# A change to a kernel

A Trainium2 kernel in Tile. Each change is traced through the code before it is run; then its result is given, and at the end why.

## The inputs

From the reference program:

~~~python
D_MODEL = 2048
BATCH = 1
SEQ = 256
DEPTH = 1
D_MIX = D_MODEL
D_MLSTM = D_MIX // 2
D_HGRN = D_MIX - D_MLSTM
M_HEADS = 4
M_DV = D_MLSTM // M_HEADS
M_DQK = M_DV // 2
H_HEADS = 8
H_DH = D_HGRN // H_HEADS
CONV_W = 4
CHUNK = 64
D_FF = int(math.ceil(8 * D_MODEL / 3 / 256)) * 256
N_MOD = 6
EPS = 1e-5
DEEPNORM_ALPHA = (2 * DEPTH) ** 0.25
DEEPNORM_BETA = (8 * DEPTH) ** -0.25
IN_COLS = (2 * M_HEADS * M_DQK,
           D_MLSTM,
           D_MLSTM,
           M_HEADS,
           M_HEADS,
           D_HGRN,
           D_HGRN,
           D_HGRN,
           D_HGRN)
D_IN = sum(IN_COLS)
SPLIT_IDX = tuple(int(s) for s in np.cumsum(IN_COLS)[:-1])
kernel_name = "hymba_mlstm_hgrn2_deepnorm_adaln"
_first_inputs = setup_inputs
_narrow_inputs = setup_inputs
~~~

The reference program's inputs, by name, type and shape:

~~~text
x: float32 [1, 256, 2048]
c: float32 [1, 2048]
w_mod: float32 [1, 2048, 12288]
b_mod: float32 [1, 12288]
w_in: float32 [1, 2048, 7176]
conv_w: float32 [1, 4, 1024]
conv_b: float32 [1, 1024]
b_igate: float32 [1, 4]
b_fgate: float32 [1, 4]
mlstm_norm_w: float32 [1, 1024]
hgrn_norm_w: float32 [1, 1024]
lb_logits: float32 [1, 1024]
w_out: float32 [1, 2048, 2048]
ln1_g: float32 [1, 2048]
ln1_b: float32 [1, 2048]
w_gate: float32 [1, 2048, 5632]
w_up: float32 [1, 2048, 5632]
w_down: float32 [1, 5632, 2048]
ln2_g: float32 [1, 2048]
ln2_b: float32 [1, 2048]
~~~

## The kernel

This version passes the check below. Parts that the changes do not touch are left out, as marked.

~~~python
import concourse.bass as bass
from concourse import mybir
F32 = mybir.dt.float32
F32R = mybir.dt.float32r
U8 = mybir.dt.uint8
AF = mybir.ActivationFunctionType
ALU = mybir.AluOpType
P = 128
T = 256
D = 2048
KT = D // P
DFF = 5632
FB = DFF // P
ALPHA = 2.0 ** 0.25
EPS = 1e-5
LEVELS = (2, 4, 8, 16, 32)
SECT = {"fq": 3080, "qk": 0, "i": 5128, "g": 6152, "v": 1024, "o": 2048}
GROUP_TILES = [("fq", 0), ("fq", 1), ("fq", 2), ("fq", 3), ("qk", 0), ("qk", 1), ("g", 0), ("g", 1), ("i", 0), ("i", 1), ("v", 0), ("v", 1)]
LATE = ("o",)
NG = 4
KG = KT // NG
PK = {}
_at = 0
for _n, _w in (("bmod", 96), ("cw", 32), ("cb", 8), ("mn", 8), ("hn", 8), ("lb", 8), ("l1g", 16), ("l1b", 16), ("l2g", 16), ("l2b", 16), ("big", 1), ("bfg", 1), ("c", 16)):
    PK[_n] = (_at, _at + _w)
    _at += _w
NPK = _at
NCST = 576
NMK = 384
PE_SECT = ()
DVE_SECT = ()
RATE = (0.3, 1.5, 1)
CFG = dict(big=12, med=9, wr=5, mr=3, wh=3, wl=3, s5=3, t=4)
def win_plan():
    plan = []
    for k in range(KG):
        for c in range(2):
            plan.append((k, 1, SECT["fq"] + 1024 * c, 1024))
    def four(k0, s, c0):
        if s in "iv":
            plan.extend([(k0, 2, c0, 512), (k0 + 2, 2, c0, 512)])
        else:
            plan.extend([(k0, 4, c0, 256), (k0, 4, c0 + 256, 256)])
    for g in range(NG):
        for s, i in GROUP_TILES[4 if g == 0 else 0 :]:
            four(g * KG, s, SECT[s] + 512 * i)
    for s in LATE:
        for i in range(2):
            for g in range(NG):
                four(g * KG, s, SECT[s] + 512 * i)
    return plan
def build(nc, tc, d):
    from contextlib import ExitStack
    with ExitStack() as ctx:
        cst = ctx.enter_context(tc.tile_pool(name="cst", bufs=1))
        wr = ctx.enter_context(tc.tile_pool(name="wr", bufs=CFG["wr"]))
        wh = ctx.enter_context(tc.tile_pool(name="wh", bufs=CFG["wh"]))
        wl = ctx.enter_context(tc.tile_pool(name="wl", bufs=CFG["wl"]))
        mr = ctx.enter_context(tc.tile_pool(name="mr", bufs=CFG["mr"]))
        big = ctx.enter_context(tc.tile_pool(name="big", bufs=CFG["big"]))
        med = ctx.enter_context(tc.tile_pool(name="med", bufs=CFG["med"]))
        sm = ctx.enter_context(tc.tile_pool(name="sm", bufs=2))
        psp = ctx.enter_context(tc.tile_pool(name="psp", bufs=8, space=bass.MemoryType.PSUM))
        cnt = [0]
        def A(dt=F32, n=2048, name="a"):
            cnt[0] += 1
            return big.tile([P, n], dt, tag="a", name=f"{name}{cnt[0]}")
        def M(n=1024, name="m"):
            cnt[0] += 1
            return med.tile([P, n], F32, tag="m", name=f"{name}{cnt[0]}")
        def ps():
            cnt[0] += 1
            return psp.tile([P, 512], F32, tag="ps", name=f"ps{cnt[0]}")
        def S(n, tag, p=P, bufs=None, dt=F32):
            cnt[0] += 1
            kw = {} if bufs is None else {"bufs": bufs}
            return sm.tile([p, n], dt, tag=tag, name=f"{tag}{cnt[0]}", **kw)
        sets = {AF.Exp: "natural_log_exp_and_others", AF.Ln: "natural_log_exp_and_others", AF.Silu: "silu_and_others", AF.Sigmoid: "sigmoid_and_others"}
        table = {"set": None, "load": None, "used": []}
        order = mybir.DependencyInfo(mybir.DependencyClass.NoSync, mybir.DependencyReason.DATA)
        def use_set(f):
            if table["set"] == sets[f]:
                return
            load = nc.scalar.preload_act_table_set(sets[f]).ins
            for i in table["used"]:
                tc.add_manual_dep(load, i.name, order, reason="table")
            table.update(set=sets[f], load=load, used=[])
        def act(out, in_, f, **kw):
            if f in sets:
                use_set(f)
            i = nc.scalar.activation(out, in_, f, **kw).ins
            if f in sets:
                tc.add_manual_dep(i, table["load"].name, order, reason="table")
                table["used"].append(i)
        tt = nc.vector.tensor_tensor
        ts = nc.vector.tensor_scalar
        stt = nc.vector.scalar_tensor_tensor
        mm = nc.tensor.matmul
        cb = A(name="cb")
        crow = M(name="crow")
        nc.sync.dma_start(crow[0:1], d["c"][:, 0:1024])
        nc.sync.dma_start(crow[64:65], d["c"][:, 1024:2048])
        pk = cst.tile([P, NPK], F32, name="pk")
        nc.sync.dma_start(pk, d["pk"])
        kc = cst.tile([P, NCST], F32, name="kc")
        mk = cst.tile([P, NMK], U8, name="mk")
        def pc(n, i=0, w=1):
            return pk[:, PK[n][0] + i : PK[n][0] + i + w]
        ident = kc[:, 0:128]
        eps = cst.tile([P, 1], F32, name="eps")
        nc.gpsimd.memset(eps, EPS)
        ones = {}
        for n in (128, 256, 768, 2048):
            ones[n] = cst.tile([P, P], F32, name=f"ones{n}")
            nc.gpsimd.memset(ones[n], 1.0 / n)
        one = cst.tile([P, P], F32, name="one1")
        nc.gpsimd.memset(one, 1.0)
        for i in range(4):
            o = ps()
            p0 = 64 * (i // 2)
            mm(o, one[p0 : p0 + 1, :], crow[p0 : p0 + 1, 512 * (i % 2) : 512 * (i % 2) + 512], start=True, stop=True)
            act(cb[:, 512 * i : 512 * i + 512], o, AF.Silu)
        init = cst.tile([P, 96], F32, name="init")
        nc.vector.tensor_copy(init, pc("bmod", 0, 96))
        for s in (1, 2, 4, 5):
            ts(init[:, 16 * s : 16 * s + 16], pc("bmod", 16 * s, 16), 1.0, None, ALU.add)
        ca = cst.tile([P, 16], F32, name="ca")
        act(ca, pc("c", 0, 16), AF.Silu)
        modc = cst.tile([P, 96], F32, name="modc")
        def mod(j):
            a = S(1, "ma", bufs=4)
            for w in range(2):
                t = mr.tile([P, 1024], F32, tag="m", name=f"m{j}_{w}")
                nc.sync.dma_start(t, d["wmod"][2 * j + w])
                i0, o = (init[:, j : j + 1], a) if w == 0 else (a, modc[:, j : j + 1])
                nc.vector.tensor_tensor_reduce(t, t, cb[:, 1024 * w : 1024 * w + 1024], 1.0, i0, ALU.mult, ALU.add, o)
                yield
        def run(gen):
            for _ in gen:
                pass
        def mod_pe(i, s):
            acc = psp.tile([P, 512], F32, tag="ps", name=f"mp{s}")
            for k in range(KT):
                for w in range(2):
                    t = mr.tile([P, 1024], F32, tag="m", name=f"mk{s}_{k}_{w}")
                    nc.sync.dma_start(t, d["wmk"][2 * (KT * i + k) + w])
                    for j in range(4):
                        q = slice(32 * j, 32 * j + 32)
                        mm(acc[q, T * w : T * w + T], ca[:, k : k + 1].broadcast_to([P, 32]), t[:, T * j : T * j + T], start=k == 0 and w == 0, stop=k == KT - 1, tile_position=(0, 32 * j), skip_group_check=True)
                    if k < KT - 1 or w == 0:
                        yield
            row = S(512, "s5", bufs=CFG["s5"])
            act(row, acc, AF.Copy)
            o = ps()
            for j in range(4):
                nc.tensor.transpose(o[:, P * j : P * j + P], row[:, P * j : P * j + P], ident)
            for w in range(2):
                for e in range(2):
                    c = slice(16 * s + 8 * w + e, 16 * s + 8 * w + 8, 2)
                    a = P * (2 * w + e)
                    tt(modc[:, c], o[:, a : a + P : 32], init[:, c], ALU.add)
            yield
        def col(s, k):
            return modc[:, 16 * s + k : 16 * s + k + 1]
        def wtile(src, n=2048, cut=1024):
            for a in range(0, n, cut):
                m = min(cut, n - a)
                cnt[0] += 1
                r = wr.tile([P, 1024], F32, tag="w", name=f"wr{cnt[0]}")
                nc.sync.dma_start(r[:, :m], src[a // cut][:, :m])
                h = wh.tile([P, 1024], F32R, tag="h", name=f"wh{cnt[0]}")
                act(h[:, :m], r[:, :m], AF.Copy)
                l = wl.tile([P, 1024], F32R, tag="l", name=f"wl{cnt[0]}")
                tt(l[:, :m], r[:, :m], h[:, :m].bitcast(F32), ALU.subtract)
                yield h, l
        def split(hi, lo, src):
            act(hi, src, AF.Copy)
            tt(lo, src, hi.bitcast(F32), ALU.subtract)
        def pair(n):
            return [A(F32R, name=f"{n}h{i}") for i in range(2)], [A(F32R, name=f"{n}l{i}") for i in range(2)]
        def kt(tiles, k):
            t = tiles[k // 8]
            return t[:, (k % 8) * T : (k % 8) * T + T]
        def gB(banks, h, l, nk, n, uh, ul, k0, first, last):
            for b in range(n // P):
                o = banks[b // 2][:, (b % 2) * T : (b % 2) * T + T]
                for k in range(nk):
                    wsl = slice(k * n + b * P, k * n + b * P + P)
                    st = first and k == 0 and b % 2 == 0
                    en = last and k == nk - 1
                    mm(o, h[:, wsl], kt(uh, k0 + k), start=st, stop=False, skip_group_check=True)
                    mm(o, h[:, wsl], kt(ul, k0 + k), start=False, stop=False, skip_group_check=True)
                    mm(o, l[:, wsl], kt(uh, k0 + k), start=False, stop=en, skip_group_check=True)
        def gA(banks, h, l, nk, n, uh, ul, k0, first, last):
            for t in range(2):
                o = banks[t][:, :n]
                for k in range(nk):
                    w = slice(k * n, k * n + n)
                    a = kt(uh, k0 + k)[:, t * P : t * P + P]
                    b = kt(ul, k0 + k)[:, t * P : t * P + P]
                    mm(o, a, h[:, w], start=first and k == 0, stop=False, skip_group_check=True)
                    mm(o, a, l[:, w], start=False, stop=False, skip_group_check=True)
                    mm(o, b, h[:, w], start=False, stop=last and k == nk - 1, skip_group_check=True)
        uh, ul = pair("u")
        xt = {}
        def make_u(k):
            u = S(T, "t", bufs=CFG["t"])
            if k % 4 == 0:
                xt["t"] = M(name="xT")
                nc.sync.dma_start(xt["t"], d["x"][k // 4])
            act(u, xt["t"][:, (k % 4) * T : (k % 4) * T + T], AF.Identity, scale=col(1, k), bias=col(0, k))
            split(kt(uh, k), kt(ul, k), u)
        acc = {"q": A(name="q"), "f": A(name="f"), "i": A(name="i"), "g": A(name="g"), "qk": A(name="qk"), "v": A(name="v")}
        def evac(g, s, i, b):
            if s == "fq":
                o = acc["q" if i < 4 else "f"][:, (i % 4) * 512 : (i % 4) * 512 + 512]
            elif s in "iv":
                o = acc[s][:, i[1] * 1024 + i[0] * 512 : i[1] * 1024 + i[0] * 512 + 512]
            else:
                o = acc[s][:, i * 512 : i * 512 + 512]
            if g == 0:
                act(o, b, AF.Copy)
            else:
                tt(o, b, o, ALU.add)
        wi = [0]
        def next_win():
            i = wi[0]
            wi[0] += 1
            return wtile(d["win"][i])
# ... lines 230 to 243 left out
        def four(s, banks, k0, first, last):
            for c, (h, l) in enumerate(next_win()):
                if s in "iv":
                    gA(banks, h, l, 2, 512, uh, ul, k0 + 2 * c, first and c == 0, last and c == 1)
                else:
                    gB(banks[c : c + 1], h, l, 4, 256, uh, ul, k0, first, last)
                yield c
        def group_tile(g, s, i):
            banks = [ps(), ps()]
            for c in four(s, banks, g * KG, True, True):
                if s not in "iv":
                    evac(g, s, 2 * i + c, banks[c])
                yield
            if s in "iv":
                for j in range(2):
                    evac(g, s, (i, j), banks[j])
        def full_k(s, i, out):
            banks = [ps(), ps()]
            for g in range(NG):
                for _ in four(s, banks, g * KG, g == 0, g == NG - 1):
                    yield
            for j, b in enumerate(banks):
                if s == "v":
                    act(out[:, j * 1024 + i * 512 : j * 1024 + i * 512 + 512], b, AF.Copy)
                else:
                    act(out[:, i * 1024 + j * 512 : i * 1024 + j * 512 + 512], b, AF.Copy)
        def kgroup(g):
            todo = []
            if g < NG - 1:
                for k in range((g + 1) * KG, (g + 2) * KG):
                    todo += [mod(16 + k), mod(k), k]
            tiles = GROUP_TILES[4:] if g == 0 else GROUP_TILES
            n, done, total = 0, 0, 5 * KG if todo else 0
            def more(upto):
                nonlocal done
                while done < upto:
                    if isinstance(todo[0], int):
                        make_u(todo.pop(0))
                        done += 1
                    elif next(todo[0], 0) is None:
                        done += 1
                    else:
                        todo.pop(0)
            for s, i in tiles:
                for _ in group_tile(g, s, i):
                    n += 1
                    more(total * n // (2 * len(tiles)))
                    yield s, i
        for g in range(NG - 1):
            run(kgroup(g))
        def v3(t, h=8):
            return t.rearrange("p (h t) -> p h t", h=h)
        lbt = S(32, "lbt", bufs=1)
        lb, lnm = lbt[:, 16:24], lbt[:, 24:32]
        yy = {}
        def lower_bound():
            e, pr = lbt[:, 0:8], lbt[:, 8:16]
            tt(e, pc("lb", 0, 8), pc("lb", 0, 8), ALU.subtract)
            act(e, e, AF.Exp)
            nc.vector.reciprocal(pr, e)
            tt(pr, pr, e, ALU.mult)
            tt(lb, pr, pr, ALU.subtract)
            act(lnm, lb, AF.Ln, scale=-1.0, bias=1.0)
        def hgrn(hf):
            W = 1024
            hs = slice(hf * W, hf * W + W)
            q, f, gg, iv = acc["q"][:, hs], acc["f"][:, hs], acc["g"][:, hs], acc["i"]
            t1 = M(name="t1")
            act(t1, f, AF.Abs)
            act(t1, t1, AF.Exp, scale=-1.0)
            act(t1, t1, AF.Ln, bias=1.0)
            ls = M(name="ls")
            stt(ls, f, 0.0, t1, ALU.min, ALU.subtract)
            t2 = M(name="t2")
            ts(t2, f, -1.0, 80.0, ALU.mult, ALU.min)
            act(t2, t2, AF.Exp)
            for h in range(4):
                sl = slice(h * T, h * T + T)
                act(t2[:, sl], t2[:, sl], AF.Ln, scale=lb[:, 4 * hf + h : 4 * hf + h + 1], bias=1.0)
            yield
            lf = M(name="lf")
            tt(lf, ls, t2, ALU.add)
            b = M(name="b")
            nc.vector.tensor_tensor_scan(b, rm, lf, 0.0, ALU.mult, ALU.add)
            yield
            for h in range(4):
                sl = slice(h * T, h * T + T)
                stt(ls[:, sl], ls[:, sl], lnm[:, 4 * hf + h : 4 * hf + h + 1], f[:, sl], ALU.add, ALU.subtract)
            kb = M(name="kb")
            tt(kb, ls, b, ALU.subtract)
            act(ls, ls, AF.Exp)
            kk = ls
            yield
            act(lf, lf, AF.Exp)
            tt(lf, q, lf, ALU.mult)
            yield
            cm = S(512, "cm", bufs=1)
            def blocks(l, r):
                o = ps()
                for i in range(8):
                    for j in range(2):
                        c = slice(i * P + 64 * j, i * P + 64 * j + 64)
                        mm(o[64 * j : 64 * j + 64, 64 * i : 64 * i + 64], l[:, c], r[:, c], start=True, stop=True, tile_position=(0, 64 * j), skip_group_check=True)
                return o
            def bc(ap):
                return ap.rearrange("p (o t) -> p o t", o=1).broadcast_to([P, 8, 64])
            c3 = cm.rearrange("p (i t) -> p i t", t=64)
            o = blocks(kk, q)
            tt(c3, o.rearrange("p (i t) -> p i t", t=64), bc(kc[:, 128:192]), ALU.mult)
            def merge(o, li):
                nc.vector.copy_predicated(c3, bc(mk[:, 64 * li : 64 * li + 64]), o.rearrange("p (i t) -> p i t", t=64))
            merge(blocks(kk, lf), 0)
            yield
            for li, c in enumerate(LEVELS):
                w = M(name="lv")
                n = W // (2 * c)
                def v(t, two, lo=0, hi=c):
                    return t.rearrange("p (n two c) -> p n two c", two=2, c=c)[:, :, two, lo:hi]
                ref = v(b, 0, c - 1, c).broadcast_to([P, n, c])
                tt(v(w, 0), v(kb, 0), ref, ALU.add)
                tt(v(w, 1), v(b, 1), ref, ALU.subtract)
                act(w, w, AF.Exp)
                tt(v(w, 1), v(w, 1), v(q, 1), ALU.mult)
                merge(blocks(w, w), li + 1)
                if c == 32:
                    AT = [M(768, name="AT") for _ in range(2)]
                    A4 = [t.rearrange("p (h s t) -> p h s t", h=2, s=3) for t in AT]
                    c4 = cm.rearrange("p (g h s t) -> p g h s t", g=2, h=2, s=2)
                    for e in range(2):
                        nc.gpsimd.memset(AT[e], 0.0)
                        for j in range(2):
                            pr = slice(64 * j, 64 * j + 64)
                            act(A4[e][pr, :, 0:3:2, 64 * j : 64 * j + 64], c4[pr, e], AF.Copy)
                yield
            ke = M(name="ke")
            qe = M(name="qe")
            c4 = lambda t: t.rearrange("p (h c t) -> p h c t", h=4, c=4)
            for c in range(3):
                tt(c4(ke)[:, :, c, :], c4(kb)[:, :, c, :], c4(b)[:, :, c, 63:64].broadcast_to([P, 4, 64]), ALU.add)
            act(c4(ke)[:, :, 0:3, :], c4(ke)[:, :, 0:3, :], AF.Exp)
            act(c4(qe)[:, :, 1:4, :], c4(b)[:, :, 1:4, :], AF.Exp)
            e3 = S(8, "eb").rearrange("p (h c) -> p h c", h=4)
            nc.vector.tensor_copy(e3, c4(qe)[:, :, 1:3, 63])
            tt(c4(qe)[:, :, 1:4, :], c4(qe)[:, :, 1:4, :], c4(q)[:, :, 1:4, :], ALU.mult)
            yield
            o = ps()
            for i in range(8):
                a = i * P
                mm(o[0:64, 64 * i : 64 * i + 64], ke[:, a : a + 64], qe[:, a + 64 : a + 128], start=True, stop=True, skip_group_check=True)
            for e in range(2):
                act(A4[e][0:64, :, 0:3:2, 64:128], o[0:64, T * e : T * e + T].rearrange("p (h s t) -> p h s t", h=2, s=2), AF.Copy)
            tt(c4(ke)[:, :, 0, :], c4(ke)[:, :, 0, :], e3[:, :, 0:1].broadcast_to([P, 4, 64]), ALU.mult)
            tt(c4(qe)[:, :, 3, :], c4(qe)[:, :, 3, :], e3[:, :, 1:2].broadcast_to([P, 4, 64]), ALU.mult)
            o = ps()
            for i in range(4):
                a = i * T
                mm(o[:, P * i : P * i + P], ke[:, a : a + P], qe[:, a + P : a + T], start=True, stop=True, skip_group_check=True)
            for e in range(2):
                act(A4[e][:, :, 1, :], o[:, T * e : T * e + T].rearrange("p (h t) -> p h t", h=2), AF.Copy)
            yield
            for hp in range(2):
                o = ps()
                for j in range(2):
                    h = 2 * hp + j
                    vc = (4 * hf + h) * P
                    mm(o[:, j * T : j * T + T], iv[:, vc : vc + P], AT[hp][:, j * 384 : j * 384 + 256], start=j == 0, stop=False, skip_group_check=True)
                    mm(o[:, j * T + P : j * T + T], iv[:, 1024 + vc : 1024 + vc + P], AT[hp][:, j * 384 + 256 : j * 384 + 384], start=False, stop=True, skip_group_check=True)
                sq = S(512, "s5", bufs=CFG["s5"])
                act(sq, o, AF.Square)
                m = ps()
                mm(m, ones[128], sq, start=True, stop=True)
                rs = S(512, "s5", bufs=CFG["s5"])
# ... lines 416 to 423 left out
        def gates():
            raw = M(576, name="wg")
            nc.sync.dma_start(raw, d["wg"])
            h = wh.tile([P, 1024], F32R, tag="h", name="wgh")[:, :576]
            l = wl.tile([P, 1024], F32R, tag="l", name="wgl")[:, :576]
            split(h, l, raw)
            o = ps()
            for k in range(KT):
                w = slice(36 * k, 36 * k + 36)
                mm(o[:36, :T], h[:, w], kt(uh, k), start=k == 0, stop=False, skip_group_check=True)
                mm(o[:36, :T], h[:, w], kt(ul, k), start=False, stop=False, skip_group_check=True)
                mm(o[:36, :T], l[:, w], kt(uh, k), start=False, stop=k == KT - 1, skip_group_check=True)
            r0, r1 = M(name="grow")[:4], M(name="grow")[:4]
            row = lambda i: (r0 if i < 4 else r1)[:, (i % 4) * T : (i % 4) * T + T]
            act(row(0), o[:4, :T], AF.Identity, bias=pc("big")[:4])
            act(row(1), o[32:36, :T], AF.Identity, bias=pc("bfg")[32:36])
            act(row(2), row(1), AF.Abs)
            act(row(2), row(2), AF.Exp, scale=-1.0)
            act(row(2), row(2), AF.Ln, bias=1.0)
            stt(row(1), row(1), 0.0, row(2), ALU.min, ALU.subtract)
            nc.gpsimd.memset(row(3), 1.0)
            nc.vector.tensor_tensor_scan(row(4), row(3), row(1), 0.0, ALU.mult, ALU.add)
            tt(row(0), row(0), row(4), ALU.subtract)
            nc.vector.tensor_tensor_scan(row(5), row(3), row(0), 0.0, ALU.mult, ALU.max)
            tt(row(4), row(4), row(5), ALU.add)
            ts(row(6), row(5), -1.0, None, ALU.mult)
            act(row(7), row(4), AF.Exp, scale=-1.0)
            o = ps()
            for t in range(2):
                nc.tensor.transpose(o[:, 4 * t : 4 * t + 4], row(0)[:, t * P : t * P + P], ident[:4, :4])
            a = S(8, "acol", bufs=1)
            act(a, o[:, :8], AF.Copy)
            gt["a"], gt["rows"] = a, r1[:, 2 * T : 4 * T]
        def conv():
            x = acc["qk"]
            for b in range(8):
                o = b * T
                y = S(T, "t", bufs=CFG["t"])
                act(y, x[:, o : o + T], AF.Identity, scale=pc("cw", 24 + b), bias=pc("cb", b))
                for j in (2, 1, 0):
                    s = 3 - j
                    stt(y[:, s:], x[:, o : o + T - s], pc("cw", 8 * j + b), y[:, s:], ALU.mult, ALU.add)
                act(x[:, o : o + T], y, AF.Silu)
                if b % 2:
                    yield
        def mlstm_p():
            qk = acc["qk"]
            gt["pr"] = A(name="pr")
            for h in range(4):
                q = qk[:, h * T : h * T + T]
                k = qk[:, 1024 + h * T : 1024 + h * T + T]
                pr = gt["pr"][:, 384 * h : 384 * h + 384]
                bm = ps()
                mm(bm[:, :T], ident[:4, h : h + 1].broadcast_to([4, P]), gt["rows"][:, :T], start=True, stop=True)
                tt(pr[:, 0:T], bm[:, 0:T], kc[:, 192 : 192 + T], ALU.add)
                tt(pr[:, T:], bm[:, P:T], kc[:, 192 + T : 192 + T + P], ALU.add)
                act(pr[:, 0:T], pr[:, 0:T], AF.Exp, bias=gt["a"][:, h : h + 1])
                act(pr[:, T:], pr[:, T:], AF.Exp, bias=gt["a"][:, 4 + h : 5 + h])
                s = ps()
                mm(s[:, 0:T], k[:, 0:P], q, start=True, stop=True, skip_group_check=True)
                mm(s[:, T : T + P], k[:, P:T], q[:, P:T], start=True, stop=True, skip_group_check=True)
                stt(pr, s[:, :384], P ** -0.5, pr, ALU.mult, ALU.mult)
                yield
        def b2(ap):
            return ap.rearrange("p (o t) -> p o t", o=1).broadcast_to([P, 2, T])
        def d3(t):
            return t.rearrange("p (o t) -> p o t", o=2)
        def mlstm_n():
            gt["hm"] = acc["qk"]
            for h in range(4):
                pr = gt["pr"][:, 384 * h : 384 * h + 384]
                hh = gt["hm"][:, 512 * h : 512 * h + 512]
                dn = ps()
                mm(dn[:, 0:T], one, pr[:, 0:T], start=True, stop=False, skip_group_check=True)
                mm(dn[:, P:T], one, pr[:, T : T + P], start=False, stop=True, skip_group_check=True)
                mm(dn[:, T:], ident[:4, h : h + 1].broadcast_to([4, P]), gt["rows"][:, T:], start=False, stop=True, skip_group_check=True)
                nm = ps()
                for j in range(2):
                    c = h * T + j * P
                    mm(nm[:, j * T : j * T + T], V[:, c : c + P], pr[:, 0:T], start=j == 0, stop=False, skip_group_check=True)
                    mm(nm[:, j * T + P : j * T + T], V[:, 1024 + c : 1024 + c + P], pr[:, T : T + P], start=False, stop=True, skip_group_check=True)
                em = S(T, "t", bufs=CFG["t"])
                act(em, dn[:, 0:T], AF.Abs)
                tt(em, dn[:, T:], em, ALU.max)
                nc.vector.reciprocal(em, em)
                tt(d3(hh), d3(nm), b2(em), ALU.mult)
                yield
                mu = ps()
                mm(mu[:, :T], ones[256], hh[:, :T], start=True, stop=False, skip_group_check=True)
                mm(mu[:, :T], ones[256], hh[:, T:], start=False, stop=True, skip_group_check=True)
                tt(d3(hh), d3(hh), b2(mu[:, :T]), ALU.subtract)
                sq = S(512, "s5", bufs=CFG["s5"])
                act(sq, hh, AF.Square)
                mm(mu[:, T:], ones[256], sq[:, :T], start=False, stop=False, skip_group_check=True)
                mm(mu[:, T:], ones[256], sq[:, T:], start=False, stop=True, skip_group_check=True)
                rs = S(T, "t", bufs=CFG["t"])
                act(rs, mu[:, T:], AF.Ln, bias=eps)
                act(rs, rs, AF.Exp, scale=-0.5)
                tt(d3(hh), d3(hh), b2(rs), ALU.mult)
                yield
        def hgrn_f():
            yy["h1"], yy["l1"] = A(F32R, name="yh"), A(F32R, name="yl")
            for i in range(0, 2048, 512):
                split(yy["h1"][:, i : i + 512], yy["l1"][:, i : i + 512], acc["q"][:, i : i + 512])
        def mlstm_f():
            yy["h0"], yy["l0"] = A(F32R, name="yh"), A(F32R, name="yl")
            for b in range(8):
                o = slice(b * T, b * T + T)
                stt(gt["hm"][:, o], gt["hm"][:, o], pc("mn", b), O[:, o], ALU.mult, ALU.mult)
                if b % 2:
                    o = slice(b * T - T, b * T + T)
                    split(yy["h0"][:, o], yy["l0"][:, o], gt["hm"][:, o])
        def step(gen):
            return next(gen, 0) is None
        from itertools import chain
        gt["x"] = 0
        rm = M(name="rm")
        nc.gpsimd.memset(rm, 1.0)
        nc.gpsimd.memset(rm.rearrange("p (c t) -> p c t", t=64)[:, :, 0:1], 0.0)
        modq = chain(*[mod_pe(PE_SECT.index(s), s) if s in PE_SECT else chain(*[mod(16 * s + k) for k in range(16)]) for s in (2, 4)])
        credit = [0.0]
        def mods_some(a):
            credit[0] += a
            while credit[0] >= 1:
                credit[0] -= 1
                next(modq, 0)
        hg = chain(hgrn(0), hgrn(1))
        def ml_early():
            yield from mlstm_p()
        me = ml_early()
        for s, i in kgroup(NG - 1):
            mods_some(RATE[0])
            if s == "qk" and "silu" not in gt:
                gt["silu"] = 1
                act(acc["q"], acc["q"], AF.Silu)
                lower_bound()
                gates()
            if s != "fq":
                step(hg)
            if s == "i" and "silu" in gt:
                del gt["silu"]
                for _ in conv():
                    pass
                act(acc["g"], acc["g"], AF.Silu)
            if s in "iv":
                step(me)
        V = acc["v"]
        while step(me):
            pass
        mn = mlstm_n()
        O = A(name="o")
# ... lines 575 to 588 left out
        def next_wo():
            i = wo[0]
            wo[0] += 1
            return wtile(d["wo"][i])
# ... lines 593 to 598 left out
        def b8(ap, n=8):
            return ap.rearrange("p (o t) -> p o t", o=1).broadcast_to([P, n, T])
        class Norm:
            def __init__(self, z, base, gcol, dve):
                self.z, self.base, self.gcol, self.dve = z, base, gcol, dve
                self.todo = []
                self.n = 0
# ... lines 606 to 617 left out
            def tick(self):
                for f in self.todo:
                    f()
                self.todo = []
            def total(self, o, n, tiles, first=True, last=True):
                if self.dve and len(tiles) > 2:
                    a = S(T, "t", bufs=CFG["t"])
                    tt(a, tiles[0], tiles[1], ALU.add)
                    for t in tiles[2:]:
                        tt(a, a, t, ALU.add)
                    tiles = [a]
                for i, t in enumerate(tiles):
                    mm(o, ones[n], t, start=first and i == 0, stop=last and i == len(tiles) - 1, skip_group_check=True)
            def shift(self):
                s = ps()
                self.total(s[:, :T], 768, [kt(self.z, k) for k in range(6)])
                self.sh = M(T, name="nsh")
                act(self.sh, s[:, :T], AF.Copy)
            def shifted(self):
                for t in (self.z[0], self.base[1]):
                    for i in range(0, 2048, 512):
                        v = v3(t[:, i : i + 512], 2)
                        tt(v, v, b8(self.sh, 2), ALU.subtract)
            def sums(self, b):
# ... lines 642 to 668 left out
                for i, x in enumerate(two + qs):
                    mm(self.ss[:, :T], ones[2048], x, start=(b == 0 or self.dve) and i == 0, stop=b == 14 and x is qs[1], skip_group_check=True)
            def done(self):
                mu = M(T, name="nmu")
                act(mu, self.mu[:, :T], AF.Copy)
                rs = M(T, name="nrs")
                act(rs, self.mu[:, :T], AF.Square)
                tt(rs, self.ss[:, :T], rs, ALU.subtract)
                act(rs, rs, AF.Ln, bias=eps)
                act(rs, rs, AF.Exp, scale=-0.5)
                return mu, rs
# ... lines 680 to 692 left out
        mu, rs = n1.done()
        use_set(AF.Silu)
        u2h, u2l = pair("w")
        sc = cst.tile([P, 64], F32, name="sc")
# ... lines 697 to 700 left out
        ts(Ag, pc("l1g", 0, 16), ALPHA, None, ALU.mult)
        ts(Ab, pc("l1b", 0, 16), ALPHA, None, ALU.mult)
        def make_u2(k):
            run(mod(48 + k))
            zk = kt(z, k)
            tt(zk, zk, mu, ALU.subtract)
            tt(zk, zk, rs, ALU.mult)
            u = S(T, "t", bufs=CFG["t"])
            act(u, zk, AF.Identity, scale=Ac[:, k : k + 1], bias=col(3, k))
            split(kt(u2h, k), kt(u2l, k), u)
        HB = FB // 2
        mods = list(range(80, 96))
        n2 = None
        wd = 0
        for half in range(2):
            hh = [A(F32R, name="hh") for _ in range(3)]
            hl = [A(F32R, name="hl") for _ in range(3)]
            def swi(j, bank):
                s = S(T, "t", bufs=CFG["t"])
                act(s, bank[:, 0:T], AF.Silu)
                tt(s, s, bank[:, T : 2 * T], ALU.mult)
                split(kt(hh, j), kt(hl, j), s)
            j0 = 0
            if half == 0:
                j0 = 8
                banks = [ps() for _ in range(8)]
                for k in range(KT):
                    make_u2(k)
                    for w, (h, l) in enumerate(wtile(d["wf"][k])):
                        for j in range(8):
                            o = banks[j][:, w * T : w * T + T]
# ... lines 732 to 772 left out
        mu, rs = n2.done()
        for k in range(0, KT, 2):
# ... lines 775 to 779 left out
            for j in range(2):
                act(o[:, j * T : j * T + T], zz[:, j * T : j * T + T], AF.Identity, scale=pc("l2g", k + j), bias=pc("l2b", k + j))
            nc.sync.dma_start(d["out"][:, k * T : k * T + 512], o)
def lay(x, c, w_mod, b_mod, w_in, conv_w, conv_b, b_igate, b_fgate, mlstm_norm_w, hgrn_norm_w, lb_logits, w_out, ln1_g, ln1_b, w_gate, w_up, w_down, ln2_g, ln2_b):
    import numpy as np
    def tile(w, k0, nk, c0, n):
        return w[k0 * P : (k0 + nk) * P, c0 : c0 + n].reshape(nk, P, n).transpose(1, 0, 2).reshape(P, nk * n)
    def cols(v):
        return v.reshape(-1, P).T
    def few(v, at):
        return np.concatenate([np.zeros((at, 1), np.float32), v.reshape(-1, 1), np.zeros((P - at - v.size, 1), np.float32)])
    wm, wi, wo, wg, wu, wd = w_mod[0], w_in[0], w_out[0], w_gate[0], w_up[0], w_down[0]
    a = {}
    a["c"] = c.reshape(1, D)
    a["wmod"] = np.ascontiguousarray(wm.T).reshape(96, P, 2, 1024).transpose(0, 2, 1, 3).reshape(192, P, 1024)
    a["wmk"] = np.concatenate([wm[:, s * D : s * D + D].reshape(KT, P, 2, 1024).transpose(0, 2, 1, 3).reshape(2 * KT, P, 1024) for s in PE_SECT] or [wm[:1, :1].reshape(1, 1, 1)])
    a["x"] = x[0].T.reshape(4, 4, P, T).transpose(0, 2, 1, 3).reshape(4, P, 1024)
    a["pk"] = np.concatenate(
        [cols(b_mod), cols(conv_w), cols(conv_b), cols(mlstm_norm_w), cols(hgrn_norm_w), cols(lb_logits), cols(ln1_g), cols(ln1_b), cols(ln2_g), cols(ln2_b), few(b_igate, 0), few(b_fgate, 32), cols(c)],
        axis=1,
    )
    pl = win_plan()
    a["win"] = np.stack([np.concatenate([tile(wi, *p), tile(wi, *q)], axis=1) for p, q in zip(pl[::2], pl[1::2])])
    z = np.zeros((D, 28), np.float32)
    a["wg"] = tile(np.concatenate([wi[:, 3072:3076], z, wi[:, 3076:3080]], axis=1), 0, KT, 0, 36)
    a["wo"] = np.stack([tile(wo, 8 - 8 * part, 8, 1024 * half + 256 * i, 256) for half in range(2) for part in range(2) for i in range(4)])
    a["wf"] = np.stack([np.concatenate([tile(wg, k, 1, 0, 1024), tile(wu, k, 1, 0, 1024)], axis=1) for k in range(KT)])
    a["wg2"] = np.stack([tile(w, 0, KT, j * P, P) for j in range(8, FB) for w in (wg, wu)])
    a["wd"] = np.stack([np.concatenate([tile(wd, 22 * half + k0, nk, j * P, 256)] + [np.zeros((P, 512), np.float32)] * (nk == 6), axis=1) for half in range(2) for j in range(0, KT, 2) for k0, nk in ((0, 8), (8, 8), (16, 6))])
    kc = np.zeros((P, NCST), np.float32)
    s = np.arange(P)
# ... lines 811 to 816 left out
    mk = np.zeros((P, NMK), np.float32)
# ... lines 818 to 824 left out
def kernel(**inputs):
# ... lines 826 to 831 left out
    d = {k: nc.dram_tensor(f"in_{k}", v.shape, mybir.dt.from_np(v.dtype), kind="ExternalInput").ap() for k, v in arrays.items()}
    d["out"] = nc.dram_tensor("out_0", (P, KT * T), F32, kind="ExternalOutput").ap()
# ... lines 834 to 839 left out
~~~

## The check

Each version is built for the chip and then run in the instruction-level simulator with its race detector on. The run must end, and the outputs must be finite and agree with the reference within bounds. A version can fail by a data race, a semaphore race, a deadlock, NaN or inf, wrong values, a read of memory that it has not written, or a refusal by the build. The simulator fills memory that was never written with NaN and refuses most reads of bytes that still belong to an earlier tile. Tile gives a tile its slot at its first write; tiles of one tag take their slots in the order in which the code first writes them, while other ready work may be reordered; a deadlock over slots is found when the kernel is built.

## Change 1, to the kernel above

~~~diff
--- before.py
+++ after.py
@@ -29,8 +29,8 @@
 NMK = 384
 PE_SECT = ()
 DVE_SECT = ()
-RATE = (0.3, 1.5, 1)
-CFG = dict(big=12, med=9, wr=5, mr=3, wh=3, wl=3, s5=3, t=4)
+RATE = (0.15, 0.75, 0.5)
+CFG = dict(big=11, med=10, wr=4, mr=2, wh=3, wl=3, s5=3, t=4, cm=2)
 def win_plan():
     plan = []
     for k in range(KG):
@@ -96,7 +96,7 @@
         ts = nc.vector.tensor_scalar
         stt = nc.vector.scalar_tensor_tensor
         mm = nc.tensor.matmul
-        cb = A(name="cb")
+        cb = [M(name="cb") for _ in range(2)]
         crow = M(name="crow")
         nc.sync.dma_start(crow[0:1], d["c"][:, 0:1024])
         nc.sync.dma_start(crow[64:65], d["c"][:, 1024:2048])
@@ -119,7 +119,7 @@
             o = ps()
             p0 = 64 * (i // 2)
             mm(o, one[p0 : p0 + 1, :], crow[p0 : p0 + 1, 512 * (i % 2) : 512 * (i % 2) + 512], start=True, stop=True)
-            act(cb[:, 512 * i : 512 * i + 512], o, AF.Silu)
+            act(cb[i // 2][:, 512 * (i % 2) : 512 * (i % 2) + 512], o, AF.Silu)
         init = cst.tile([P, 96], F32, name="init")
         nc.vector.tensor_copy(init, pc("bmod", 0, 96))
         for s in (1, 2, 4, 5):
@@ -129,36 +129,33 @@
         modc = cst.tile([P, 96], F32, name="modc")
         def mod(j):
             a = S(1, "ma", bufs=4)
+            t = mr.tile([P, 2048], F32, tag="m", name=f"m{j}")
+            nc.sync.dma_start(t, d["wmod"][j])
             for w in range(2):
-                t = mr.tile([P, 1024], F32, tag="m", name=f"m{j}_{w}")
-                nc.sync.dma_start(t, d["wmod"][2 * j + w])
                 i0, o = (init[:, j : j + 1], a) if w == 0 else (a, modc[:, j : j + 1])
-                nc.vector.tensor_tensor_reduce(t, t, cb[:, 1024 * w : 1024 * w + 1024], 1.0, i0, ALU.mult, ALU.add, o)
-                yield
+                x = t[:, 1024 * w : 1024 * w + 1024]
+                nc.vector.tensor_tensor_reduce(x, x, cb[w], 1.0, i0, ALU.mult, ALU.add, o)
+            yield
         def run(gen):
             for _ in gen:
                 pass
         def mod_pe(i, s):
             acc = psp.tile([P, 512], F32, tag="ps", name=f"mp{s}")
             for k in range(KT):
-                for w in range(2):
-                    t = mr.tile([P, 1024], F32, tag="m", name=f"mk{s}_{k}_{w}")
-                    nc.sync.dma_start(t, d["wmk"][2 * (KT * i + k) + w])
-                    for j in range(4):
-                        q = slice(32 * j, 32 * j + 32)
-                        mm(acc[q, T * w : T * w + T], ca[:, k : k + 1].broadcast_to([P, 32]), t[:, T * j : T * j + T], start=k == 0 and w == 0, stop=k == KT - 1, tile_position=(0, 32 * j), skip_group_check=True)
-                    if k < KT - 1 or w == 0:
-                        yield
+                t = mr.tile([P, 2048], F32, tag="m", name=f"mk{s}_{k}")
+                nc.sync.dma_start(t, d["wmk"][KT * i + k])
+                for j in range(4):
+                    mm(acc[32 * j : 32 * j + 32, :], ca[:, k : k + 1].broadcast_to([P, 32]), t[:, 512 * j : 512 * j + 512], start=k == 0, stop=k == KT - 1, tile_position=(0, 32 * j), skip_group_check=True)
+                if k < KT - 1:
+                    yield
             row = S(512, "s5", bufs=CFG["s5"])
             act(row, acc, AF.Copy)
             o = ps()
             for j in range(4):
                 nc.tensor.transpose(o[:, P * j : P * j + P], row[:, P * j : P * j + P], ident)
-            for w in range(2):
-                for e in range(2):
-                    c = slice(16 * s + 8 * w + e, 16 * s + 8 * w + 8, 2)
-                    a = P * (2 * w + e)
-                    tt(modc[:, c], o[:, a : a + P : 32], init[:, c], ALU.add)
+            for j in range(4):
+                c = slice(16 * s + j, 16 * s + 16, 4)
+                tt(modc[:, c], o[:, P * j : P * j + P : 32], init[:, c], ALU.add)
             yield
         def col(s, k):
             return modc[:, 16 * s + k : 16 * s + k + 1]
@@ -273,7 +270,7 @@
                 for k in range((g + 1) * KG, (g + 2) * KG):
                     todo += [mod(16 + k), mod(k), k]
             tiles = GROUP_TILES[4:] if g == 0 else GROUP_TILES
-            n, done, total = 0, 0, 5 * KG if todo else 0
+            n, done, total = 0, 0, 3 * KG if todo else 0
             def more(upto):
                 nonlocal done
                 while done < upto:
@@ -294,7 +291,7 @@
         def v3(t, h=8):
             return t.rearrange("p (h t) -> p h t", h=h)
         lbt = S(32, "lbt", bufs=1)
-        lb, lnm = lbt[:, 16:24], lbt[:, 24:32]
+        lb, oml = lbt[:, 16:24], lbt[:, 24:32]
         yy = {}
         def lower_bound():
             e, pr = lbt[:, 0:8], lbt[:, 8:16]
@@ -303,68 +300,62 @@
             nc.vector.reciprocal(pr, e)
             tt(pr, pr, e, ALU.mult)
             tt(lb, pr, pr, ALU.subtract)
-            act(lnm, lb, AF.Ln, scale=-1.0, bias=1.0)
+            ts(oml, lb, -1.0, 1.0, ALU.mult, ALU.add)
         def hgrn(hf):
             W = 1024
             hs = slice(hf * W, hf * W + W)
             q, f, gg, iv = acc["q"][:, hs], acc["f"][:, hs], acc["g"][:, hs], acc["i"]
-            t1 = M(name="t1")
-            act(t1, f, AF.Abs)
-            act(t1, t1, AF.Exp, scale=-1.0)
-            act(t1, t1, AF.Ln, bias=1.0)
-            ls = M(name="ls")
-            stt(ls, f, 0.0, t1, ALU.min, ALU.subtract)
-            t2 = M(name="t2")
-            ts(t2, f, -1.0, 80.0, ALU.mult, ALU.min)
-            act(t2, t2, AF.Exp)
+            fd = M(name="fd")
+            kk = M(name="kk")
+            act(fd, f, AF.Sigmoid)
+            act(kk, f, AF.Sigmoid, scale=-1.0)
             for h in range(4):
                 sl = slice(h * T, h * T + T)
-                act(t2[:, sl], t2[:, sl], AF.Ln, scale=lb[:, 4 * hf + h : 4 * hf + h + 1], bias=1.0)
+                g = 4 * hf + h
+                ts(fd[:, sl], fd[:, sl], oml[:, g : g + 1], lb[:, g : g + 1], ALU.mult, ALU.add)
+                ts(kk[:, sl], kk[:, sl], oml[:, g : g + 1], None, ALU.mult)
+            G = M(name="G")
+            tt(G, q, fd, ALU.mult)
             yield
-            lf = M(name="lf")
-            tt(lf, ls, t2, ALU.add)
-            b = M(name="b")
-            nc.vector.tensor_tensor_scan(b, rm, lf, 0.0, ALU.mult, ALU.add)
-            yield
-            for h in range(4):
-                sl = slice(h * T, h * T + T)
-                stt(ls[:, sl], ls[:, sl], lnm[:, 4 * hf + h : 4 * hf + h + 1], f[:, sl], ALU.add, ALU.subtract)
-            kb = M(name="kb")
-            tt(kb, ls, b, ALU.subtract)
-            act(ls, ls, AF.Exp)
-            kk = ls
-            yield
-            act(lf, lf, AF.Exp)
-            tt(lf, q, lf, ALU.mult)
-            yield
-            cm = S(512, "cm", bufs=1)
+            cm = S(512, "cm", bufs=CFG["cm"])
             def blocks(l, r):
                 o = ps()
                 for i in range(8):
                     for j in range(2):
                         c = slice(i * P + 64 * j, i * P + 64 * j + 64)
                         mm(o[64 * j : 64 * j + 64, 64 * i : 64 * i + 64], l[:, c], r[:, c], start=True, stop=True, tile_position=(0, 64 * j), skip_group_check=True)
-                return o
+                return o.rearrange("p (i t) -> p i t", t=64)
             def bc(ap):
                 return ap.rearrange("p (o t) -> p o t", o=1).broadcast_to([P, 8, 64])
             c3 = cm.rearrange("p (i t) -> p i t", t=64)
-            o = blocks(kk, q)
-            tt(c3, o.rearrange("p (i t) -> p i t", t=64), bc(kc[:, 128:192]), ALU.mult)
-            def merge(o, li):
-                nc.vector.copy_predicated(c3, bc(mk[:, 64 * li : 64 * li + 64]), o.rearrange("p (i t) -> p i t", t=64))
-            merge(blocks(kk, lf), 0)
-            yield
-            for li, c in enumerate(LEVELS):
-                w = M(name="lv")
+            tt(c3, blocks(kk, q), bc(kc[:, 128:192]), ALU.mult)
+            D = fd
+            dd, at = None, 0
+            AT = A4 = None
+            for li, c in enumerate((1, 2, 4, 8, 16, 32, 64)):
+                if c < 64:
+                    nc.vector.copy_predicated(c3, bc(mk[:, 64 * li : 64 * li + 64]), blocks(kk, G))
+                else:
+                    o = ps()
+                    for i in range(8):
+                        a = i * P
+                        mm(o[0:64, 64 * i : 64 * i + 64], kk[:, a : a + 64], G[:, a + 64 : a + 128], start=True, stop=True, skip_group_check=True)
+                    for e in range(2):
+                        act(A4[e][0:64, :, 0:3:2, 64:128], o[0:64, T * e : T * e + T].rearrange("p (h s t) -> p h s t", h=2, s=2), AF.Copy)
                 n = W // (2 * c)
-                def v(t, two, lo=0, hi=c):
-                    return t.rearrange("p (n two c) -> p n two c", two=2, c=c)[:, :, two, lo:hi]
-                ref = v(b, 0, c - 1, c).broadcast_to([P, n, c])
-                tt(v(w, 0), v(kb, 0), ref, ALU.add)
-                tt(v(w, 1), v(b, 1), ref, ALU.subtract)
-                act(w, w, AF.Exp)
-                tt(v(w, 1), v(w, 1), v(q, 1), ALU.mult)
-                merge(blocks(w, w), li + 1)
+                d3 = D.rearrange("p (n two) -> p n two", two=2)
+                k4 = kk.rearrange("p (n two c) -> p n two c", two=2, c=c)
+                g4 = G.rearrange("p (n two c) -> p n two c", two=2, c=c)
+                tt(k4[:, :, 0, :], k4[:, :, 0, :], d3[:, :, 1:2].broadcast_to([P, n, c]), ALU.mult)
+                tt(g4[:, :, 1, :], g4[:, :, 1, :], d3[:, :, 0:1].broadcast_to([P, n, c]), ALU.mult)
+                if c < 64:
+                    if dd is None:
+                        dd = M(name="dd")
+                    nd = dd[:, at : at + n]
+                    at += n
+                    tt(nd, d3[:, :, 0], d3[:, :, 1], ALU.mult)
+                    D = nd
+                yield
                 if c == 32:
                     AT = [M(768, name="AT") for _ in range(2)]
                     A4 = [t.rearrange("p (h s t) -> p h s t", h=2, s=3) for t in AT]
@@ -374,30 +365,10 @@
                         for j in range(2):
                             pr = slice(64 * j, 64 * j + 64)
                             act(A4[e][pr, :, 0:3:2, 64 * j : 64 * j + 64], c4[pr, e], AF.Copy)
-                yield
-            ke = M(name="ke")
-            qe = M(name="qe")
-            c4 = lambda t: t.rearrange("p (h c t) -> p h c t", h=4, c=4)
-            for c in range(3):
-                tt(c4(ke)[:, :, c, :], c4(kb)[:, :, c, :], c4(b)[:, :, c, 63:64].broadcast_to([P, 4, 64]), ALU.add)
-            act(c4(ke)[:, :, 0:3, :], c4(ke)[:, :, 0:3, :], AF.Exp)
-            act(c4(qe)[:, :, 1:4, :], c4(b)[:, :, 1:4, :], AF.Exp)
-            e3 = S(8, "eb").rearrange("p (h c) -> p h c", h=4)
-            nc.vector.tensor_copy(e3, c4(qe)[:, :, 1:3, 63])
-            tt(c4(qe)[:, :, 1:4, :], c4(qe)[:, :, 1:4, :], c4(q)[:, :, 1:4, :], ALU.mult)
-            yield
-            o = ps()
-            for i in range(8):
-                a = i * P
-                mm(o[0:64, 64 * i : 64 * i + 64], ke[:, a : a + 64], qe[:, a + 64 : a + 128], start=True, stop=True, skip_group_check=True)
-            for e in range(2):
-                act(A4[e][0:64, :, 0:3:2, 64:128], o[0:64, T * e : T * e + T].rearrange("p (h s t) -> p h s t", h=2, s=2), AF.Copy)
-            tt(c4(ke)[:, :, 0, :], c4(ke)[:, :, 0, :], e3[:, :, 0:1].broadcast_to([P, 4, 64]), ALU.mult)
-            tt(c4(qe)[:, :, 3, :], c4(qe)[:, :, 3, :], e3[:, :, 1:2].broadcast_to([P, 4, 64]), ALU.mult)
             o = ps()
             for i in range(4):
                 a = i * T
-                mm(o[:, P * i : P * i + P], ke[:, a : a + P], qe[:, a + P : a + T], start=True, stop=True, skip_group_check=True)
+                mm(o[:, P * i : P * i + P], kk[:, a : a + P], G[:, a + P : a + T], start=True, stop=True, skip_group_check=True)
             for e in range(2):
                 act(A4[e][:, :, 1, :], o[:, T * e : T * e + T].rearrange("p (h t) -> p h t", h=2), AF.Copy)
             yield
@@ -505,8 +476,8 @@
                 em = S(T, "t", bufs=CFG["t"])
                 act(em, dn[:, 0:T], AF.Abs)
                 tt(em, dn[:, T:], em, ALU.max)
-                nc.vector.reciprocal(em, em)
-                tt(d3(hh), d3(nm), b2(em), ALU.mult)
+                act(em, em, AF.Square)
+                act(hh, nm, AF.Copy)
                 yield
                 mu = ps()
                 mm(mu[:, :T], ones[256], hh[:, :T], start=True, stop=False, skip_group_check=True)
@@ -517,7 +488,8 @@
                 mm(mu[:, T:], ones[256], sq[:, :T], start=False, stop=False, skip_group_check=True)
                 mm(mu[:, T:], ones[256], sq[:, T:], start=False, stop=True, skip_group_check=True)
                 rs = S(T, "t", bufs=CFG["t"])
-                act(rs, mu[:, T:], AF.Ln, bias=eps)
+                stt(rs, em, EPS, mu[:, T:], ALU.mult, ALU.add)
+                act(rs, rs, AF.Ln)
                 act(rs, rs, AF.Exp, scale=-0.5)
                 tt(d3(hh), d3(hh), b2(rs), ALU.mult)
                 yield
@@ -537,9 +509,6 @@
             return next(gen, 0) is None
         from itertools import chain
         gt["x"] = 0
-        rm = M(name="rm")
-        nc.gpsimd.memset(rm, 1.0)
-        nc.gpsimd.memset(rm.rearrange("p (c t) -> p c t", t=64)[:, :, 0:1], 0.0)
         modq = chain(*[mod_pe(PE_SECT.index(s), s) if s in PE_SECT else chain(*[mod(16 * s + k) for k in range(16)]) for s in (2, 4)])
         credit = [0.0]
         def mods_some(a):
@@ -547,7 +516,13 @@
             while credit[0] >= 1:
                 credit[0] -= 1
                 next(modq, 0)
-        hg = chain(hgrn(0), hgrn(1))
+        def both(a, b):
+            for _ in a:
+                yield
+                next(b, 0)
+                yield
+            yield from b
+        hg = both(hgrn(0), hgrn(1))
         def ml_early():
             yield from mlstm_p()
         me = ml_early()
@@ -557,6 +532,8 @@
                 gt["silu"] = 1
                 act(acc["q"], acc["q"], AF.Silu)
                 lower_bound()
+                step(hg)
+                step(hg)
                 gates()
             if s != "fq":
                 step(hg)
@@ -791,8 +768,8 @@
     wm, wi, wo, wg, wu, wd = w_mod[0], w_in[0], w_out[0], w_gate[0], w_up[0], w_down[0]
     a = {}
     a["c"] = c.reshape(1, D)
-    a["wmod"] = np.ascontiguousarray(wm.T).reshape(96, P, 2, 1024).transpose(0, 2, 1, 3).reshape(192, P, 1024)
-    a["wmk"] = np.concatenate([wm[:, s * D : s * D + D].reshape(KT, P, 2, 1024).transpose(0, 2, 1, 3).reshape(2 * KT, P, 1024) for s in PE_SECT] or [wm[:1, :1].reshape(1, 1, 1)])
+    a["wmod"] = np.ascontiguousarray(wm.T).reshape(96, P, D)
+    a["wmk"] = np.concatenate([wm[:, s * D : s * D + D].reshape(KT, P, D) for s in PE_SECT] or [wm[:1, :1].reshape(1, 1, 1)])
     a["x"] = x[0].T.reshape(4, 4, P, T).transpose(0, 2, 1, 3).reshape(4, P, 1024)
     a["pk"] = np.concatenate(
         [cols(b_mod), cols(conv_w), cols(conv_b), cols(mlstm_norm_w), cols(hgrn_norm_w), cols(lb_logits), cols(ln1_g), cols(ln1_b), cols(ln2_g), cols(ln2_b), few(b_igate, 0), few(b_fgate, 32), cols(c)],
~~~

### Trace

1. Hunks in order.
 - `RATE` is halved. `CFG` becomes big 12→11, med 9→10, wr 5→4, mr 3→2, and cm=2 is new.
 - `cb` moves from one `A` tile (tag "a", 8 KiB) to two `M` tiles (tag "m", 4 KiB each). The fill writes `cb[i // 2]`.
 - `mod` and `mod_pe` use one [P,2048] tile of `mr`. `mod` yields once, and `total` becomes `3 * KG`.
 - `lnm` becomes `oml`. `hgrn` is rewritten as a multiplicative tree with tiles fd, kk, G, dd and two AT, and `cm` takes two slots.
 - `mlstm_n` folds the denominator into the norm.
 - `rm` goes. `both` interleaves the two halves, and two extra `step(hg)` come before `gates()`.
 - `lay` reshapes `wmod` and `wmk`.

2. Space per partition, main tags in KiB. Before: 96+36+20+12+12+12+6+4+2 = 200. After: 88+40+16+16+12+12+6+4+4 = 198. The constants are unchanged, so the total falls and space closes.

3. `mod`: `wm.T` has 12288 rows = 96·128, so `reshape(96, P, D)` gives `d["wmod"][j]` as [128,2048], matching the tile. Half w multiplies `cb[w]`. For i=0,1 the fill reads `crow[0:1]` into `cb[0]`, and for i=2,3 it reads `crow[64:65]` into `cb[1]`. The chain init → a → modc is kept. `PE_SECT` is empty, so `mod_pe` never runs.

4. `more`: per k the list holds two generators with one counted yield each, plus one int, which is 3. Four k give 12 = `3 * KG`. An exhausted generator returns 0 and is popped. The last int brings `done` to 12, so `todo[0]` is never read on an empty list. `modq` needs 32 credits where it needed 64, at half the rate, so the columns keep pace apart from rounding. Its draining is in lines left out.

5. `hgrn` values. Old: lf = log σ(f) + log(1+lb·e^-f), so exp(lf) = lb+(1-lb)σ(f). New: `fd·oml + lb`, the same. Old kk = exp(log σ(f) + log(1-lb) - f) = (1-lb)σ(-f), equal to the new kk. G = q·fd replaces q·exp(lf).
 Tree: at c=1 the pair (s, s+1) gives kk_s·G_t with decay f_t. The update multiplies first-half keys by D of the second block and second-half queries by D of the first. At c=2..32 the product then holds exactly the decay from s+1 to t. Masks li=0..5 cover 6·64 = 384 = `NMK`. At c=64, D has 16 values and n=8. `dd` uses 512+256+128+64+32+16 = 1008 of 1024. The arithmetic closes.

6. Is `A4` set before the c=64 branch? The `if c == 32` block runs after that level's yield and before the next trip, and `cm` already holds mask 5. It is set. After c=64, `kk[:, a:a+P]` with `G[:, a+P:a+T]` matches the old ke and qe after their e3 factors.

7. `mlstm_n`: with h = n/e, rsqrt(var(n)/e² + eps)·n/e = n·rsqrt(var(n) + eps·e²). The code forms `em` = e², then `stt(rs, em, EPS, mu[:, T:], mult, add)`. That is one PSUM input and one SBUF input on VectorE, which is legal. `em` lives in tag t with 4 slots, beside `rs`. It closes.

8. Does the interleaving read `i` or `g` too early? Steps 1 to 3 fall at the first qk trip, qk ends at 6, g at 10, i at 14 and v at 18. Resume m of half 0 is step 2m-1. The first read of `iv` is resume 10, step 19, after the loop. By then both `i` tiles are evacuated and the Silu on `acc["g"]` is issued.

9. Tag "m", 10 slots. Lasting holders are cb×2 and, after `gates`, r1, which `gt["rows"]` reads in `mlstm_n`.
 - Steps 1 and 2 add fd, kk, G twice: 8 held. In `gates`, raw makes 9 and r0 10, and r1 takes raw's slot after `split`.
 - Step 3 adds dd (10), then fd goes. Step 4 does the same for half 1. Held: cb×2, r1, two each of kk, G, dd = 9.
 - Step 15 wants AT×2, which would be 11. Does it lock? dd of half 0 is last read by the c=64 multiplies, which wait only for kk, G and their matmuls, not for AT[1]. Other ready work may pass the stalled memset, so that slot comes free.
 - Step 16 wants two more. dd of half 1 gives one. kk of half 0 gives the other after the step-17 matmuls, which need one PSUM bank out of eight; only the c=64 bank of half 1 is stuck. Tight, but no cycle shows.

10. Tag "a", 11 slots, first part. uh, ul = 4 and acc = 6 make 10, and `pr` makes 11. Before, `cb` made it 12 of 12. O follows once f is dead after each half's first step. The balance is equal here, because `cb` left with the slot it used.

11. Tag "a", FFN part. Here `cb` did not last to the end in the old kernel. `u2h, u2l = pair("w")` holds 4. `hh` and `hl` are `A` tiles, 3 each. `HB` = 22 slices at 8 per tile needs all 3, so 6. z is read by `kt(z, k)` for k up to 15, so 2 tiles of 2048 columns, a width that only `A` gives at that space. The sum is 12.

12. Are the 12 live together?
 - u2: half 1 computes gate and up for j = 22..43 from the full contraction (`wg2` holds all KT), so all four tiles are read after half 0.
 - z: `make_u2` normalises `zk` in place and stores no other copy. The residual α·(z·l1g+l1b), prepared by `Ag` and `Ab`, must still come from it.
 - hh, hl of half 0: `wd` takes (0,8), (8,8), (16,6) for every output pair, so hh[0] is read through the last pair, after slices 16..21 exist.
 In the old kernel `cb` was dead once `mods` (80..95) had run. Those columns are the gate of this same down projection, and the twelfth slot came free in time. Now the pool has only 11.

13. Can reordering free one, as in step 9? At slice 16, hh[2] takes slot 11 and hl[2] has none. hh[0] is released only after all eight output pairs have read it. Each pair's third weight piece multiplies `hl[2]`, so it keeps its `wh` slot. There are 3 such slots taken in code order, so after about three pairs the weights stall. u2 waits for half 1, whose work and weights lie behind. z waits for the down result. No holder can finish. The down projection's loop and z's allocation are in left-out lines, but the tile counts follow from printed ones.

14. Weighing. The gating algebra, tree, norm folding, layouts and the "m" pool close. The FFN asks for 12 live tiles of tag "a" against `big=11`, with no release possible, on every schedule. The forecast is a deadlock over slots, found when the kernel is built. The remaining doubt is the hidden handling of z.

Verdict before the run: it deadlocks (chance of passing: 13 in 100).

### Result

The version deadlocked.

~~~text
DeadlockException: Deadlock detected!
Tile hl483_5541 (needed by I-7955, InstTensorTensor from kernel.py::175) is waiting for a slot of tag 'a' of pool 'big' (bufs=11); all of that tag's slots are held by hh478_5536, hh479_5537, hh480_5538, hl481_5539, hl482_5540, wh0474_5526, wh1475_5527, wl0476_5528, wl1477_5529, z401_4386, z402_4387.
Tile t657_8455 (needed by I-8456, InstActivation from kernel.py::91) is waiting for a slot of tag 't' of pool 'sm' (bufs=4); all of that tag's slots are held by t633_7951, t639_8077, t645_8203, t651_8329.
Tile wh677_8910 (needed by I-8911, InstActivation from kernel.py::91) is waiting for a slot of tag 'h' of pool 'wh' (bufs=3); all of that tag's slots are held by wh669_8709, wh670_8739, wh676_8880.
Tile wr682_9019 (needed by I-9020, InstDMACopy from kernel.py::167) is waiting for a slot of tag 'w' of pool 'wr' (bufs=4); all of that tag's slots are held by wr677_8908, wr679_8929, wr680_8959, wr681_8989.
If the tiles on a line above must be live at the same time, raise bufs= for their tag or give some of them another tag.
  line 811, in kernel: with tile.TileContext(nc) as tc:
~~~

## Trying a fix

Steps 11 to 13 found this: `hl483` is `hl[2]`, refused because three `hh`, two `hl`, four u2 tiles and `z401`, `z402` hold all 11 slots of `a`. The repair needs a twelfth slot, paid for from `wr`, whose tiles are only staging.

~~~diff
--- before.py
+++ after.py
@@ -31,5 +31,5 @@
 DVE_SECT = ()
 RATE = (0.15, 0.75, 0.5)
-CFG = dict(big=11, med=10, wr=4, mr=2, wh=3, wl=3, s5=3, t=4, cm=2)
+CFG = dict(big=12, med=10, wr=2, mr=2, wh=3, wl=3, s5=3, t=4, cm=2)
 def win_plan():
     plan = []
~~~

The twelfth slot of tag `a` takes `hl[2]`, so the down projection can finish and the stalls in `t`, `h` and `w` dissolve. It adds 8 KiB and two `w` slots give 8 back: the total stays 198. A `w` tile is freed once its `h` and `l` exist, so two slots add no cycle. The remaining risk is a fault in values or ordering that the build error hid, perhaps in left-out lines. Chance of passing: 83 in 100.

The patched version passed the check.

The run confirms that twelve slots of tag `a` and two of `w` build, run and agree with the reference; the patched version was not run on a chip. The patch cures the fault. It gives up the change's `big=11` and leaves weight staging two tiles where the change had four, so fewer weight loads can wait ahead. `big=12` and `wr=2` were run only together. That the down projection could finish rested on its loop, which is among the left-out lines; the run bears it out. No other printed place needs the same mend.

## Why change 1 failed

The rule that decides is printed under the check: a tile takes its slot at its first write, and a deadlock over slots is found at the build. A phase therefore needs as many slots as it has tiles that cannot be released before one another. Before the change `big=12` gave the FFN its twelfth. Moving `cb` to tag "m" paid for a smaller pool only while `cb` lived; that it was dead by then is likely but not shown, since the lines that run the last mods are left out.

On a chip. The build stops while the instructions are being ordered, so no program exists and nothing reaches a chip.

The trace in hindsight. Steps 11 to 13 decided it.

Step 13 is off in "after about three pairs the weights stall". The third `wd` entry is cut into two tiles, and both need `hl[2]`. Six weight tiles and, likely, one bank make seven counter values a pair, so `wh669` and `wh670` belong to one pair and `wh676` to the next. `wh677` finds no slot, so the stall comes in the second pair.

Step 12's account of z and of `cb` rested on left-out lines. The message settles that z holds two slots; when `cb` was released is not shown.

The patched version ran to the end with the tree, the gates and the norm folding of steps 5 and 7 in it, and its outputs agree with the reference within bounds. Step 9's tight count for tag "m" also held, with `med=10` unchanged.

To carry over. When a change moves one tile out of a shared tag and lowers its `bufs` by one, count the live tiles at every later phase too, because the moved tile may already have been dead where the pool is fullest.
